# A change to a kernel

A Trainium2 kernel in raw Bass. Each change is traced through the code before it is run; then its result is given, and at the end why.

## The inputs

From the reference program:

~~~python
D_MODEL = 1024
BATCH = 1
SEQ = 256
DEPTH = 1
GRID_W = 64
CTX_LEN = 256
D_MIX = D_MODEL
D_POOL = D_MIX // 2
POOL_WINDOWS = (2, 4, 8, 16)
POOL_GW = D_POOL // len(POOL_WINDOWS)
D_ATTN = D_MIX - D_POOL
NA_HEADS = 8
NA_HEAD_DIM = D_ATTN // NA_HEADS
NA_KH_MAX = 8
NA_KW = 16
D_IN = D_POOL + 3 * D_ATTN
PEER_HEADS = 8
PEER_NKEYS = 128
PEER_N_EXPERTS = PEER_NKEYS * PEER_NKEYS
PEER_TOPK = 16
PEER_DKEY = 256
PEER_TOKEN_BLOCK = 128
N_MOD = 6
EPS = 1e-6
HG_HEADS = 8
HG_DK = 128
HG_DV = 128
HG_WIDTH = HG_HEADS * HG_DK
HG_VWIDTH = HG_HEADS * HG_DV
HG_CHUNK = 64
NSA_HEADS = 16
NSA_KV = 4
NSA_GROUP = NSA_HEADS // NSA_KV
NSA_DH = 64
NSA_WIDTH = NSA_HEADS * NSA_DH
NSA_KVW = NSA_KV * NSA_DH
CMP_LEN = 32
CMP_STRIDE = 16
CMP_HIDDEN = 256
SEL_BLOCK = 64
SEL_TOPK = 16
WINDOW = 512
Q_BLOCK = 64
ROPE_THETA = 500000.0
ROPE_DIM = NSA_DH // 4
D_FF = 4 * D_MODEL
PLE_DIM = 256
NEG = -1e30
N_IN = int(sum(IN_SIZES))
_drawn_inputs = setup_inputs
def setup_inputs(seed=0):
    out = dict(first_inputs(seed))
    for name, value in second_inputs(seed + 1).items():
        if name != "x":
            out[name + "_2"] = value
    return out
def setup_inputs(seed=0):
    import zlib
    import numpy as np
    out = dict(_drawn_inputs(seed))
    spreads = {}
    factors = {'ada_b': 3.403, 'norm1_g': 3.552, 'na_rpb': 8.0, 'cmp_pe_k_2': 8.0, 'norm2_g': 3.219}
    for name, (base, spread) in spreads.items():
        noise = np.random.default_rng([zlib.crc32(name.encode()), seed]).standard_normal(out[name].shape)
        drawn = base * np.exp(spread * noise) if base else spread * noise
        out[name] = jnp.asarray(drawn.astype(out[name].dtype))
    for name, factor in factors.items():
        out[name] = (out[name] * factor).astype(out[name].dtype)
    return out
~~~

## The kernel

This version passes the check below. Parts that the changes do not touch are left out, as marked.

~~~python
from contextlib import ExitStack
import math
import numpy as np
import concourse.bass as bass
from concourse import mybir
P = 128
T = 256
TT = T // P
D = 1024
C = D // P
RING = 4
UNIT = 2048
GRID = 64
KW = 16
NA_H = 8
DH = 64
HP = 16
TOPK = 16
# ... lines 19 to 39 left out
CMP = (T - 32) // 16 + 1
HG_H = 8
# ... lines 42 to 44 left out
NEG = -1e30
# ... lines 46 to 53 left out
UNITS = {}
LATE_GATE = {"gb": 0, "w_out2": 1, "mlp": 2, "ple_gate": 3}
_n = 0
for _name, _count in (("ada", 8), ("w_in", 8), ("band", 1), ("w_out", 4), ("wq", 8)):
    UNITS[_name] = _n
# ... lines 59 to 65 stand in the diff
            continue
        if _t == 1 and _name in LATE_GATE:
            UNITS["late_gate", LATE_GATE[_name]] = _n
            _n += 1
        UNITS[_name, _t] = _n
        _n += _count
# ... lines 72 to 84 left out
for _name, _count in (("ada_b", 48), ("norm1_g", 8), ("norm2_g", 8), ("c", 8), ("c_ctx", 8),
                      ("pool_scale", 4), ("pre_mix", 8), ("pre_mlp", 8), ("lb_logits", 16)):
# ... lines 87 to 92 left out
for _name, _count in (("causal", P), ("cmp_add", 2 * CMP), ("cmp_keep", 2 * CMP), ("rope_cos", T),
                      ("rope_sin", T), ("rope_swap", P), ("level_pack", LEVELS * 32),
                      ("scan_keep", P), ("post_mix", 8), ("post_mlp", 8)):
# ... lines 96 to 99 left out
def constants():
    first = np.zeros((P, 2 * P + GRID + 32), np.float32)
    first[:, 2 * P + GRID:] = np.tile(np.eye(32), (4, 1))
# ... lines 103 to 107 left out
    first[:, 2 * P:2 * P + GRID] = np.tile(np.where(inside, 0.0, NEG), (2, 1))
# ... lines 109 to 132 left out
        half = 1 << level
# ... lines 134 to 139 left out
    for g, w in enumerate((2, 4, 8, 16)):
        lo, hi = np.clip(t - w // 2, 0, T), np.clip(t + w // 2, 0, T)
# ... lines 142 to 145 left out
def build(nc, weights, ada_weights, x, ctx_in, cols_in, rows_in, gnorm_in, const1, const2, rpb, pool_w, keys_in, experts,
          gate_w, pe_t, w2_in, p_t, out):
    with ExitStack() as stack:
        def sb(name, shape, dt=F32):
            return stack.enter_context(nc.sbuf_tensor(name, shape, dt))
        def sem(name):
            return stack.enter_context(nc.semaphore(name))
# ... lines 153 to 163 left out
        ident = c1[:, 0:P]
# ... lines 165 to 172 left out
            def take(self, *shape):
                n = math.prod(shape)
                ap = arena[:, self.at:self.at + n]
                self.at += n
                assert self.at <= ARENA, self.at
                if len(shape) == 2:
                    return ap.rearrange("p (a b) -> p a b", a=shape[0])
                if len(shape) == 3:
                    return ap.rearrange("p (a b c) -> p a b c", a=shape[0], b=shape[1])
                return ap
# ... lines 183 to 252 left out
        pe_cols = a3.take(2, 16)
# ... lines 254 to 259 left out
        vsw = a3.take(2, 512)
        kcvc = a3.take(4, T)
        hi_first = a3.take(D)
        k_across = a3.take(HG_H, P)
        OWN = (a3.at, BUF_AT + 5 * UNIT)
        class Own:
            def __init__(self, t):
                a = Area(OWN[t])
# ... lines 268 to 287 stand in the diff
                self.o_nat = self.side = self.hat3 = flat(self.level_x[0])
                self.hat = flat(self.level_x[1])
                self.o_sq = self.ple = flat(self.cum)
                self.scratch = flat(self.ad)
                self.hid = flat(self.ad)[:, 0:512].rearrange("p (k n) -> p k n", k=2)
# ... lines 293 to 298 left out
                self.k_rot = inner.take(4, P)
# ... lines 300 to 306 stand in the diff
                self.at_stat = a.take(3, 16)
                self.at_pt = (a if t == 0 else Area(OWN[0])).take(self.n_pt, 512)
                self.end = max(self.end, a.at)
        own_of = [Own(t) for t in range(TT)]
        assert own_of[0].end <= OWN[1] - D and own_of[1].end <= ARENA, (own_of[0].end, own_of[1].end)
        banks = stack.enter_context(nc.psum_tensor("bank", [P, 8 * 512], F32))
# ... lines 313 to 315 left out
        filled = [sem(f"bank_filled{b}") for b in range(8)]
        emptied = [sem(f"bank_emptied{b}") for b in range(8)]
# ... lines 318 to 363 left out
        level_ready = sem("level_ready")
# ... lines 365 to 369 left out
        cmp_copied = sem("cmp_copied")
        cmp_in_ready = sem("cmp_in_ready")
# ... lines 372 to 375 left out
        at_neg = sem("at_neg")
# ... lines 377 to 382 stand in the diff
        JOB = {}
        bank_of, turn_of = [], []
        ring_at = {}
        LOW, HIGH = (0, 1, 2, 3), (4, 5, 6, 7)
        def jobs(name, n, ring=LOW):
            JOB[name] = len(bank_of)
            for _ in range(n):
                b = ring[ring_at.get(ring, 0) % len(ring)]
                ring_at[ring] = ring_at.get(ring, 0) + 1
                turn_of.append(bank_of.count(b))
                bank_of.append(b)
# ... lines 394 to 405 left out
        def attention_jobs(name, rounds, between=(), ring=MOST):
# ... lines 407 to 422 left out
        for g in range(SLOTS // GROUP):
            if g in QUERY_AFTER:
                jobs(("wq", *QUERY_AFTER[g]), 1)
            if g in KEY_AFTER:
                jobs(("key", *KEY_AFTER[g]), 1)
        jobs(("x_nat", 0), 2, (4, 5)), jobs("peer", 2, (6, 7))
        jobs("gate2", 2, (2, 3)), jobs(("x_nat", 1), 2, (0, 1))
        def is_packed(t, n):
# ... lines 431 to 437 stand in the diff
            low, high = (LOW, HIGH) if t else ((2, 3, 4, 5), (6, 7))
            jobs(("u_t", t), 2, low), jobs(("hqf", t), 4, low)
            if t == 0:
                jobs(("row", 1), 2, low)
            if t:
                jobs(("h_t", 0), 2, low)
            jobs(("hi_hg", t), 4, low)
            for n in range(8):
# ... lines 446 to 455 stand in the diff
            jobs(("at_sum", t), NSA_H // 2, LAST), jobs(("branch_b", t), 2, high)
            if t:
                jobs(("late_gate", 1), 1, high)
            jobs(("m_t", t), 2, low), jobs(("w_out2", t), 2, high), jobs(("ple", t), 2, high)
            if t == 0:
                jobs(("row", 2), 2, low)
            if t:
                jobs(("late_gate", 2), 1, high)
            jobs(("v_t", t), 2, low), jobs(("up", t), MLP_N, low), jobs(("mlp", t), 2, high)
            if t:
                jobs(("late_gate", 3), 1, high)
                jobs(("h_t", t), 2, low), jobs(("ple_gate", t), 4, high)
        JOB["late_gate", 0] = JOB[("at", 1), "between", 0]
        def counts(*names):
            return {name: n + 1 for n, name in enumerate(names)}
        RES_AT = counts(*(("w_out", t) for t in range(TT)),
                        *((name, 0) for name in ("peer", "gain", "mix")), ("peer", 1), ("gain", 1), ("mlp", 0),
# ... lines 473 to 477 left out
        def bank(j):
            return psum[bank_of[j]]
        def is_filled(eng, j):
            eng.wait_ge(filled[bank_of[j]], turn_of[j] + 1)
        def is_emptied(eng, j):
            eng.wait_ge(emptied[bank_of[j]], turn_of[j] + 1)
# ... lines 484 to 520 left out
        def _(sp):
            sp.dma_start(cols[:], cols_in).then_inc(cols_loaded, 16)
            sp.dma_start(c1[:], const1).then_inc(c1_loaded, 16)
            def first(s):
# ... lines 525 to 540 left out
            sp.dma_start(row, rows_in[0:1, :].broadcast_to([P, D])).then_inc(row_loaded, 16)
            def stay(k):
                sp.dma_start(stay_at[k], weights[N_UNITS + STAY.index(k)]).then_inc(stay_loaded[k], 16)
# ... lines 544 to 567 left out
        def _(pool):
# ... lines 569 to 573 left out
            for a in range(N_ADA):
# ... lines 575 to 582 left out
                if a == LATE_WEIGHED - 1:
                    pool.wait_ge(bias_loaded, 64)
                    pool.wait_ge(c1_loaded, 16)
                    for t in range(TT):
                        flat = bias_of[t].rearrange("p h (i c) -> p (h i) c", c=GRID)
# ... lines 588 to 609 left out
            pool.dma_start(gnorm, gnorm_in.broadcast_to([P, P])).then_inc(const2_loaded, 16)
            pool.dma_start(gw, gate_w).then_inc(const2_loaded, 16)
            pool.dma_start(pt, p_t).then_inc(const2_loaded, 16)
            pool.dma_start(pe_cols, pe_t).then_inc(const2_loaded, 16)
# ... lines 614 to 632 left out
        def _(pe):
            mm = nc.tensor.matmul
            def unit(u):
                pe.wait_ge(loaded[u % RING], 16 * (u // RING + 1))
                return ring[u % RING]
            def pass_previous(ins, u):
                if u:
                    ins.then_inc(passed[(u - 1) % RING], 1)
            def open_job(j):
                if turn_of[j]:
                    pe.wait_ge(emptied[bank_of[j]], turn_of[j])
                return bank(j)
# ... lines 645 to 807 left out
            def na_scores(r):
                pair, t, js = r % 4, r // 4, [JOB["na", "s", 2 * r + par] for par in range(2)]
# ... lines 810 to 853 left out
            def between(r):
# ... lines 855 to 988 left out
            def token_unit(u, b, at, t):
                w = unit(u).rearrange("p (c n) -> p c n", c=C)
                for c in range(C):
                    last = mm(b[:, at:at + 256], act_t[:, c, t * P:t * P + P], w[:, c, :],
                              start=(c == 0), stop=(c == C - 1))
                    if c == 0:
                        pass_previous(last, u)
                return last
            def unit_pair(one, u, j, t):
                b = open_job(j)
                one(u, b, 0, t)
                one(u + 1, b, 256, t).then_inc(filled[bank_of[j]], 1)
# ... lines 1001 to 1022 left out
            def all_emptied(j, n):
                for k in range(n):
                    is_emptied(pe, j + k)
# ... lines 1026 to 1052 left out
            def gain_row(r, name):
                pe.wait_ge(const2_loaded, 6 * 16)
                for half in range(2):
                    j = JOB["row", r] + half
                    b = open_job(j)
                    for m in range(4):
                        at = 4 * half + m
                        last = mm(b[:, m * P:m * P + P], const(name)[:, at:at + 1].broadcast_to([P, P]), ident,
                                  start=True, stop=True)
                    last.then_inc(filled[bank_of[j]], 1)
# ... lines 1063 to 1068 stand in the diff
                pe.wait_ge(hat_ready, HAT_AT["u", t])
                turn("u_t", t, own.hat3)
                all_emptied(JOB["u_t", t], 2)
                for k in range(4):
                    unit_pair(column_unit, UNITS["hq_hf", t] + 2 * k, JOB["hqf", t] + k, t)
# ... lines 1074 to 1081 left out
                for n in range(8):
# ... lines 1083 to 1086 left out
                    if n < 7:
                        pe.wait_ge(level_ready, 8 * t + n + 1)
# ... lines 1089 to 1099 left out
                    for g in range(2):
                        j = JOB["level", t, n] + g
                        b = open_job(j)
                        for m in range(4):
                            h = 4 * g + m
                            for rows, columns in QUADRANTS[n]:
# ... lines 1106 to 1121 stand in the diff
                b = open_job(j)
                for c in range(C):
                    last = mm(b[:, 0:48], act_t[:, c, now], gw[:, c, :], start=(c == 0), stop=(c == C - 1))
                last.then_inc(filled[bank_of[j]], 1)
                for n in range(8):
# ... lines 1127 to 1133 stand in the diff
                    b = open_job(j)
                    for m in range(4):
# ... lines 1136 to 1161 stand in the diff
                for k in range(4):
                    is_emptied(pe, JOB["nsa", t, k])
                for k in range(3):
                    j = JOB["rope", t] + k
                    mm(open_job(j), const("rope_swap"), own.nq[:, 4 * k:4 * k + 4, :] if k < 2 else own.ksw,
                       start=True, stop=True).then_inc(filled[bank_of[j]], 1)
# ... lines 1168 to 1174 stand in the diff
                                  fold, start=True, stop=True)
                last.then_inc(filled[bank_of[j]], 1)
# ... lines 1177 to 1225 left out
                def at_values(r):
# ... lines 1227 to 1232 left out
                    for c in cs:
                        s, g = JOB["at_sum", t] + c, c // 2
                        for branch in range(2):
                            for tile in range(t + 1):
                                m = branch * 2 + tile if t else 2 * (c % 2) + branch
                                for par in range(2):
                                    lo = par * DH
                                    last = mm(bank(s)[lo:lo + DH, 0:P],
                                              vsw[:, branch, tile * 256 + g * DH:tile * 256 + g * DH + DH],
# ... lines 1242 to 1244 left out
                def gb_pair(r):
# ... lines 1246 to 1252 stand in the diff
                if t:
                    late_gate(1)
                pe.wait_ge(merged_ready, MERGED_AT["mix", t])
                turn("m_t", t, own.ga)
                all_emptied(JOB["m_t", t], 2)
# ... lines 1258 to 1267 left out
                if t:
# ... lines 1269 to 1272 left out
                    for k in range(4):
                        j = JOB["ple_gate", t] + k
                        token_unit(UNITS["ple_gate", t] + k, open_job(j), 0, t).then_inc(filled[bank_of[j]], 1)
# ... lines 1276 to 1278 left out
        def _(act):
            fn = nc.scalar.activation
            def square(n, t, src, scratch):
                before = ROOT_AT[n, t] - 1
                act.wait_ge(root, before)
                fn(scratch, src, ACT.Square, accum_out=stat[:, n, 0, t:t + 1]).then_inc(squares, 1)
# ... lines 1285 to 1293 left out
            def evacuate(j, dst, scale=1.0, func=ACT.Copy):
                is_filled(act, j)
                fn(dst, bank(j)[:, :], func, scale=scale).then_inc(emptied[bank_of[j]], 1)
# ... lines 1297 to 1311 left out
            def take_row(k):
                j = JOB["ada_row"] + k
                is_filled(act, j)
                fn(ada_row[:, k * 256:k * 256 + 256], bank(j)[:, 0:256], ACT.Copy).then_inc(emptied[bank_of[j]], 1)
# ... lines 1316 to 1325 left out
            flat2 = lambda ap: ap.rearrange("p a b -> p (a b)")
# ... lines 1327 to 1359 left out
            for r in range(N_NA // 2 + 2):
# ... lines 1361 to 1372 left out
                for n in (2 * r - 2, 2 * r - 1):
                    if 0 <= n < N_NA:
# ... lines 1375 to 1378 left out
                        fn(na_pt[:, n % 4, :], bank(j)[:, :], ACT.Copy).then_inc(emptied[bank_of[j]], 1)
# ... lines 1380 to 1397 left out
            def tile_key(k, t):
                j = JOB["key", k, t]
                is_filled(act, j)
                fn(score[:, t, k * 256:k * 256 + 256], bank(j)[:, 0:256], ACT.Copy).then_inc(emptied[bank_of[j]], 1)
# ... lines 1402 to 1420 left out
            for g in range(SLOTS // GROUP):
# ... lines 1422 to 1425 left out
                for n, part in enumerate(parts):
                    at = slice(part[0], part[-1] + 1)
                    act.wait_ge(dots_ready, part[-1] + 1)
# ... lines 1429 to 1433 left out
                    for k in part:
# ... lines 1435 to 1437 left out
                        fn(diag[:, k % 4, :], ident, ACT.Copy, scale=factors[:, 0, k:k + 1]).then_inc(diag_ready, 1)
# ... lines 1439 to 1459 left out
            def beat(t, n=1):
                if t:
                    return
                for _ in range(n):
                    for g in pairs_at(beats[0]):
                        pair_factors(g)
                    beats[0] += 1
            def next_row(r):
                act.dma_start(row, rows_in[r:r + 1, :].broadcast_to([P, D])).then_inc(row_loaded, 16)
# ... lines 1469 to 1481 left out
            def take_sums(name, t, dst, func=ACT.Copy):
                for half in range(2):
                    evacuate(JOB[name, t] + half, dst[:, half * 512:half * 512 + 512], func=func)
            def first_norm(n, t):
                act.wait_ge(res_ready, RES_AT[{3: "peer", 4: "gain"}[n], t])
                square(n, t, res[:, t, :], own_of[t].scratch)
            def take_late_gate(k):
# ... lines 1489 to 1494 stand in the diff
                    load_root()
# ... lines 1496 to 1512 left out
                for k in range(4):
                    dst, func = (own.hi, ACT.Copy) if k < 2 else (own.hg, ACT.Silu)
                    evacuate(JOB["hi_hg", t] + k, dst[:, (k % 2) * 512:(k % 2) * 512 + 512], func=func)
                    if k == 1:
                        act.wait_ge(hg_pre, t + 1)
                        fn(flat2(own.logf), flat2(own.hk), ACT.Ln).then_inc(hg_log, 1)
                    beat(t, 2)
                for n in range(8):
# ... lines 1521 to 1526 left out
                    else:
                        fn(flat2(x), flat2(x), ACT.Exp).then_inc(level_exp, 1)
                    if n % 2:
                        j, k = JOB["nsa", t, n // 2], n // 2
                        dst = own.nq[:, 4 * k:4 * k + 4, :] if k < 2 else kcvc[:, :, now] if k == 2 else own.ksw
# ... lines 1532 to 1550 left out
                j = JOB["vsw", t]
                is_filled(act, j)
                fn(vsw[:, :, t * 256:t * 256 + 256], bank(j).rearrange("p (b n) -> p b n", b=2), ACT.Copy)\
                    .then_inc(emptied[bank_of[j]], 1)
                j = JOB["gates", t]
# ... lines 1556 to 1584 stand in the diff
                is_filled(act, j)
                fn(cmp_h[:, :, :, own.n0:own.n1], bank(j)[:, 0:4 * 32].rearrange("p (k g n) -> p k g n", k=4, g=NSA_G)
                   [:, :, :, 0:own.n1 - own.n0], ACT.Gelu_apprx_tanh).then_inc(emptied[bank_of[j]], 1)
# ... lines 1588 to 1621 left out
                def at_copy(n):
# ... lines 1623 to 1626 left out
                    fn(own.at_pt[:, n % own.n_pt, :], bank(j)[:, :], ACT.Copy).then_inc(emptied[bank_of[j]], 1)
                def at_sum(c):
                    j = JOB["at_sum", t] + c
                    is_filled(act, j)
                    fn(own.yb_t[:, c, :], bank(j)[:, 0:P], ACT.Copy).then_inc(emptied[bank_of[j]], 1)
                for r in range(AT_ROUNDS[t] + 1 + t):
# ... lines 1633 to 1637 left out
                        if 0 <= n < items:
                            at_copy(n)
# ... lines 1640 to 1647 stand in the diff
                        at_sum(2 * r - 2)
                        at_sum(2 * r - 1)
# ... lines 1650 to 1655 stand in the diff
                load_root()
                take_sums("w_out2", t, own.side)
                for half in range(2):
                    is_emptied(act, JOB["w_out2", t] + half)
                square(5, t, own.side, own.gb)
# ... lines 1661 to 1671 left out
                for k in range(MLP_N):
# ... lines 1673 to 1680 left out
                    if (t, k) == (0, MLP_N - 4):
                        act.wait_ge(freed1[ROW1_BUF], len(range(ROW1_BUF, SLOTS, N_BUF1)))
                        act.dma_start(row1, rows_in[0:1, :].broadcast_to([P, D])).then_inc(row1_loaded, 16)
# ... lines 1684 to 1695 left out
                if t:
# ... lines 1697 to 1699 left out
                    last_gate, first = own_of[0].side, own_of[0]
                    for k in range(4):
                        is_emptied(act, JOB["late_gate", k])
                    fn(last_gate, last_gate, ACT.Sigmoid).then_inc(gate_ready, 1)
                    act.wait_ge(merged_ready, MERGED_AT["ple", 0])
                    square(8, 0, first.ple, first.gb)
                    def last_square(k):
                        at = slice(k * 256, k * 256 + 256)
                        act.wait_ge(merged_ready, MERGED_AT["ple", t] + k)
                        fn(own.gb[:, at], own.ple[:, at], ACT.Square, accum_out=ostat[:, 0, k:k + 1]).then_inc(part_squares, 1)
                    for k in range(4):
                        j = JOB["ple_gate", t] + k
                        is_filled(act, j)
                        fn(own.side[:, k * 256:k * 256 + 256], bank(j)[:, 0:256], ACT.Sigmoid).then_inc(emptied[bank_of[j]], 1)
# ... lines 1714 to 1719 left out
                    fn(stat[:, 8, 1, 1:2], ostat[:, 0, 3:4], ACT.Sqrt, scale=1.0 / D, bias=ostat[:, 1, 1:2]).then_inc(root, 1)
# ... lines 1721 to 1724 left out
        def _(dve):
# ... lines 1726 to 1731 left out
            def flat(ap):
                return ap.rearrange("p a b -> p (a b)")
# ... lines 1734 to 1737 left out
            def weigh(n):
# ... lines 1739 to 1741 left out
                dst = weighted[:, n % 4, :]
# ... lines 1743 to 1790 left out
            def evacuate(j, dst):
                is_filled(dve, j)
                v.tensor_copy(dst, bank(j)[:, :]).then_inc(emptied[bank_of[j]], 1)
            def add_out(t):
# ... lines 1795 to 1803 left out
                v.tensor_tensor(res[:, t, :], res[:, t, :], scratch, ALU.add).then_inc(res_ready, 1)
            def out_hat(t):
                v.tensor_scalar(hat_of_tile[t], res[:, t, :], inverse_root(2, t), None, ALU.mult).then_inc(hat_ready, 1)
            def add_peer():
                for half in range(2):
# ... lines 1809 to 1811 left out
                    v.tensor_tensor(res[:, 0, at], res[:, 0, at], bank(j), ALU.add).then_inc(emptied[bank_of[j]], 1)
# ... lines 1813 to 1898 left out
            def rank(c, step):
# ... lines 1900 to 1904 left out
                pair = TOPK * TOPK
# ... lines 1906 to 2010 left out
            def beat(t, n=1):
                if t:
                    return
                for _ in range(n):
                    for g in pairs_at(beats[0]):
                        pair_share(g)
                    beats[0] += 1
# ... lines 2018 to 2053 left out
            def add_normed(n, t, src, r, scratch):
                link(norm_gained(n, r, t, scratch, src))
                v.tensor_tensor(res[:, t, :], res[:, t, :], scratch, ALU.add).then_inc(res_ready, 1)
            def hat_of(n, t, dst):
                v.tensor_scalar(dst, res[:, t, :], inverse_root(n, t), None, ALU.mult).then_inc(hat_ready, 1)
            def level_exponent(own, t, n):
# ... lines 2060 to 2083 left out
                else:
                    v.tensor_copy(xv[:, :, 0, :], cv[:, :, 0, :])
                    v.tensor_tensor(xv[:, :, 1, :], cv[:, :, 1, :], total[0], ALU.add).then_inc(level_arg, 1)
            def level_scale(own, t, n):
                half = 1 << n
                dve.wait_ge(level_exp, 8 * t + n + 1)
                if n == 7:
                    x, by = (k_across, own.hk) if t == 0 else (own.level_x[1], own.hq)
                    v.tensor_tensor(flat(x), flat(x), flat(by), ALU.mult).then_inc(level_ready, 1)
# ... lines 2093 to 2096 left out
                v.tensor_tensor(xv[:, :, 1, :], xv[:, :, 1, :], qv[:, :, 1, :], ALU.mult).then_inc(level_ready, 1)
            level_pack = const("level_pack").rearrange("p (l t) -> p l t", l=LEVELS).bitcast(I32)
            def level_take(own, t, n):
# ... lines 2100 to 2104 left out
                v.copy_predicated(own.pack, mask.unsqueeze(1).broadcast_to([P, HG_H, 32]),
                                  bank(j)[:, 0:HG_H * 32].rearrange("p (h t) -> p h t", h=HG_H)).then_inc(emptied[bank_of[j]], 1)
# ... lines 2107 to 2109 left out
            def first_norms(t):
# ... lines 2111 to 2115 left out
                else:
# ... lines 2117 to 2123 left out
                    v.tensor_tensor(res[:, 1, :], res[:, 1, :], summed, ALU.add).then_inc(res_ready, 1)
                norm_gained(3, 0, t, res[:, t, :], res[:, t, :]).then_inc(res_ready, 1)
# ... lines 2126 to 2131 stand in the diff
                    first_norms(0)
# ... lines 2133 to 2138 left out
                hq, hk = own.hq, own.hk
# ... lines 2140 to 2161 left out
                for n in range(8):
# ... lines 2163 to 2166 left out
                    beat(t)
                    level_scale(own, t, n)
# ... lines 2169 to 2176 stand in the diff
                some = slice(8 * t, 8 * t + 8)
                o3 = lambda ap: ap.rearrange("p (a b) -> p a b", b=P)
                if t == 0:
                    link(v.memset(own.cmp_in.rearrange("p k (l g n) -> p (k l g) n", l=16, g=NSA_G)[:, :, 7:8], 0.0))
                link(v.tensor_tensor(own.o_sq, own.o_nat, own.o_nat, ALU.mult))
                link(v.tensor_reduce(ostat[:, 0, some], o3(own.o_sq), AX.X, ALU.add))
                v.tensor_scalar(ostat[:, 1, some], ostat[:, 0, some], 1.0 / P, EPS, ALU.mult, ALU.add).then_inc(ovar, 1)
                beat(t)
                dve.wait_ge(oroot, t + 1)
                link(v.reciprocal(ostat[:, 3, some], ostat[:, 2, some]))
                link(v.tensor_tensor(o3(own.o_nat), o3(own.o_nat), ostat[:, 3, some].unsqueeze(2).broadcast_to([P, 8, P]),
# ... lines 2188 to 2201 stand in the diff
                    dst, src = (own.q_rot[:, 4 * k:4 * k + 4, :], own.nq[:, 4 * k:4 * k + 4, :]) if k < 2 else \
                        (own.k_rot, own.ksw)
# ... lines 2204 to 2206 left out
                    link(v.tensor_tensor(dst, src, cos, ALU.mult))
# ... lines 2208 to 2219 left out
                add = const("cmp_add")[:, t * CMP:t * CMP + CMP].unsqueeze(1).broadcast_to(wide)
# ... lines 2221 to 2227 left out
                v.tensor_tensor(s3, s3, st[0].unsqueeze(2).broadcast_to(wide), ALU.add).then_inc(cmp_arg, 1)
                beat(t)
                dve.wait_ge(cmp_exp, t + 1)
                link(v.tensor_reduce(st[1], s3, AX.X, ALU.add))
                link(v.reciprocal(st[2], st[1]))
                link(v.tensor_tensor(st[3], st[2], own.gates[:, 0:NSA_H], ALU.mult))
                link(v.tensor_tensor(s3, s3, keep, ALU.mult))
                v.tensor_tensor(cmp_p.rearrange("p (h n) -> p h n", h=NSA_H)[:, :, 0:CMP], s3,
# ... lines 2236 to 2242 stand in the diff
                width = P * (t + 1)
                items, per = 2 * AT_ROUNDS[t], 2 if t else 4
                heads_gate = own.gates[:, NSA_H:3 * NSA_H].rearrange("p (b g m r) -> p g r m b", b=2, g=NSA_G, m=2)
# ... lines 2246 to 2252 left out
                def at_normalise(k):
# ... lines 2254 to 2261 left out
                    else:
# ... lines 2263 to 2265 left out
                        last = v.tensor_tensor(pv, pv, st[:, 12:16].unsqueeze(2).broadcast_to([P, per, P]), ALU.mult)
                    last.then_inc(at_norm, 1)
                at_max(0)
                for k in range(items):
                    beat(t, 2)
                    if k + 1 < items:
# ... lines 2272 to 2279 stand in the diff
                    is_emptied(dve, JOB["branch_b", t] + k)
                v.tensor_tensor(own.ga, own.ga, own.gb, ALU.add).then_inc(merged_ready, 1)
# ... lines 2282 to 2295 left out
                first = own_of[0]
# ... lines 2297 to 2299 left out
                v.tensor_tensor(first.ple, first.ple, first.side, ALU.mult).then_inc(merged_ready, 1)
# ... lines 2301 to 2309 left out
                v.tensor_scalar(ostat[:, 1, 1:2], ostat[:, 1, 0:1], 1.0 / D, EPS, ALU.mult, ALU.add).then_inc(rest_ready, 1)
                inverse = inverse_root(8, t)
                for k in range(2):
                    at = slice(k * 512, k * 512 + 512)
                    link(v.scalar_tensor_tensor(own.hat[:, at], own.ple[:, at], inverse, row[:, at], ALU.mult, ALU.mult))
                    v.tensor_tensor(res[:, t, at], res[:, t, at], own.hat[:, at], ALU.add).then_inc(res_ready, 1)
# ... lines 2316 to 2318 left out
def column_units(w):
    return [w[:, n:n + 256].reshape(C, P, 256).transpose(1, 0, 2).reshape(P, UNIT) for n in range(0, w.shape[1], 256)]
# ... lines 2321 to 2329 left out
def kernel(**inputs):
# ... lines 2331 to 2335 left out
    first, second, band = constants()
# ... lines 2337 to 2342 left out
    part = lambda name, n: w2[:, at[name]:at[name] + n]
    def compress_units(w):
        w = w.reshape(2, 16, DH, 256).transpose(0, 2, 1, 3).reshape(P, 16 * 256)
        return [w[:, :UNIT], w[:, UNIT:]]
    ada_units = column_units(ada)
    stages = {
        "ada": ada_units[:ADA_ROW], "w_in": [column_units(a["w_in"][0])[k] for k in W_IN_ORDER],
        "band": [band], "w_out": row_units_of(a["w_out"][0]),
        "wq": column_units(a["peer_wq"][0]),
    }
    block = {
# ... lines 2354 to 2361 stand in the diff
        "ple": row_units_of(a["w_ple_2"][0]), "ple_gate": row_units_of(a["w_ple_gate_2"][0]),
    }
    stages.update({(name, t): units for name, units in block.items() for t in range(TT)})
    stages["ple_gate", 1] = column_units(a["w_ple_gate_2"][0])
    stages.update({("late_gate", k): [unit] for k, unit in enumerate(column_units(a["w_ple_gate_2"][0]))})
# ... lines 2367 to 2405 left out
~~~

## The check

Each version is built for the chip and then run in the instruction-level simulator with its race detector on. The run must end, and the outputs must be finite and agree with the reference within bounds. A version can fail by a data race, a semaphore race, a deadlock, NaN or inf, wrong values, a read of memory that it has not written, or a refusal by the build. The simulator fills memory that was never written with NaN and refuses most reads of bytes that still belong to an earlier tile.

## Change 1, to the kernel above

~~~diff
--- before.py
+++ after.py
@@ -59,7 +59,7 @@
     _n += _count - (len(STAY) if _name == "wq" else 0)
 QUERY_UNIT = {k: UNITS["wq"] + k - sum(s < k for s in STAY) for k in range(8) if k not in STAY}
 for _t in range(TT):
-    for _name, _count in (("hq_hf", 8), ("hi_hg", 8), ("nsa", 8), ("vs_vw", 2), ("ga", 4), ("wk1", 2), ("wv1", 2),
+    for _name, _count in (("hq_hf", 8), ("hi_hg", 8), ("nsa", 8), ("vs_vw", 2), ("ga_cmp", 8),
                           ("branch_a", 4), ("gb", 4), ("branch_b", 4), ("w_out2", 4),
                           ("ple", 1), ("mlp", 32), ("ple_gate", 4)):
         if _t == 0 and _name == "ple_gate":
@@ -268,20 +268,19 @@
                 self.hqf = a.take(16, P)
                 self.hq, self.hk = self.hqf[:, 0:8, :], self.hqf[:, 8:16, :]
                 self.ya_t, self.yb_t, self.q_rot = self.hq, self.hq, self.hk
-                self.hi = a.take(D) if t else hi_first
+                self.hi = hi_first
                 self.hg = a.take(D)
                 self.gb = self.hg
                 self.nq = a.take(8, P) if t else act_t[:, :, P:T]
                 self.ksw = a.take(4, P)
                 self.ga = a.take(D)
                 self.gates = a.take(48)
+                own_cmp = a.take(2, 16 * 32) if t else None
                 later = a.at
                 self.level_x = [a.take(HG_H, P), a.take(HG_H, P)]
                 self.cum = a.take(HG_H, P)
                 self.ad = a.take(HG_H, P)
                 self.pack = a.take(HG_H, 32)
-                if t:
-                    self.ax = a.take(HG_H, P)
                 self.end = a.at
                 flat = lambda ap: ap.rearrange("p a b -> p (a b)")
                 self.logf = self.level_x[0]
@@ -300,7 +299,7 @@
                 assert inner.at <= a.at
                 self.n0, self.n1 = (0, 7) if t == 0 else (7, CMP)
                 self.cols = NSA_G * (self.n1 - self.n0)
-                self.cmp_in = a.take(2, 16 * 32)
+                self.cmp_in = own_cmp if t else a.take(2, 16 * 32)
                 self.cmp_s = a.take(NSA_H * CMP)
                 self.cmp_pt = self.cmp_rows = a.take(512)
                 self.cmp_stat = a.take(4 * NSA_H)
@@ -377,6 +376,7 @@
         at_norm = sem("at_norm")
         merged_ready = sem("merged_ready")
         gate_ready = sem("gate_ready")
+        gb_ready = sem("gb_ready")
         part_squares = sem("part_squares")
         rest_ready = sem("rest_ready")
         stored = sem("stored")
@@ -431,7 +431,7 @@
             return n not in QUADRANTS
         def level_banks(t, n):
             return 1 if is_packed(t, n) else 2
-        GB_AT = ((1, 2), (2, 5))
+        GB_AT = ((1, 2), (1, 3, 5, 7))
         AT_ROUNDS = (NSA_G, NSA_H // 2)
         AT_FROM = (0, 2 * NSA_G)
         for t in range(TT):
@@ -446,10 +446,14 @@
                 if n % 2 == 0:
                     jobs(("nsa", t, n // 2), 1, low)
                 jobs(("level", t, n), level_banks(t, n), low)
-            if t:
-                jobs("across", 2, low)
-            jobs(("vsw", t), 1, low), jobs(("gates", t), 1, low), jobs(("o", t), 2, low), jobs(("ga", t), 2, low)
-            jobs(("cmp_row", t), 2, low), jobs(("ya_t", t), 2, low), jobs(("rope", t), 3, low)
+            jobs(("vsw", t), 1, low), jobs(("gates", t), 1, low), jobs(("o", t), 2, low)
+            if t == 0:
+                jobs("k_turned", 2, low), jobs(("ga", t, 0), 1, low), jobs(("cmp_row", t, 0), 1, low)
+                jobs(("ga", t, 1), 1, low), jobs("state", 2, low), jobs(("cmp_row", t, 1), 1, low)
+            else:
+                for k in range(2):
+                    jobs(("ga", t, k), 1, low), jobs(("cmp_row", t, k), 1, low)
+            jobs(("ya_t", t), 2, low), jobs(("rope", t), 3, low)
             jobs(("cmp_hid", t), 1, low), jobs(("cmp_out", t), 2, low), jobs(("cmp_s", t), 1, low)
             jobs(("branch_a", t), 2, high), jobs(("cmp_t", t), 1, low)
             attention_jobs(("at", t), AT_ROUNDS[t], (0,) * t + GB_AT[t], MOST if t else low)
@@ -1063,6 +1067,23 @@
             def late_gate(k):
                 j = JOB["late_gate", k]
                 token_unit(UNITS["late_gate", k], open_job(j), 0, 0).then_inc(filled[bank_of[j]], 1)
+            def turn_first_keys():
+                for g in range(2):
+                    j = JOB["k_turned"] + g
+                    b = open_job(j)
+                    for m in range(4):
+                        last = nc.tensor.transpose(b[:, m * P:m * P + P], k_across[:, 4 * g + m, :], ident)
+                    last.then_inc(filled[bank_of[j]], 1)
+            def first_state():
+                keys_turned = own_of[0].hk
+                all_emptied(JOB["k_turned"], 2)
+                for g in range(2):
+                    j = JOB["state"] + g
+                    b = open_job(j)
+                    for m in range(4):
+                        h = 4 * g + m
+                        last = mm(b[:, m * P:m * P + P], keys_turned[:, h, :], hi_first[:, h * P:h * P + P], start=True, stop=True)
+                    last.then_inc(filled[bank_of[j]], 1)
             def second_block(t):
                 own, now = own_of[t], slice(t * P, t * P + P)
                 of_act = lambda i: act_t[:, i, now]
@@ -1106,16 +1127,6 @@
                                 last = mm(b[rows, m * P + columns.start:m * P + columns.stop], x[:, h, rows],
                                           x[:, h, columns], start=True, stop=True)
                         last.then_inc(filled[bank_of[j]], 1)
-                if t:
-                    pe.wait_ge(level_ready, 16)
-                    for g in range(2):
-                        j = JOB["across"] + g
-                        b = open_job(j)
-                        for m in range(4):
-                            h = 4 * g + m
-                            last = mm(b[:, m * P:m * P + P], k_across[:, h, :], own.level_x[1][:, h, :],
-                                      start=True, stop=True)
-                        last.then_inc(filled[bank_of[j]], 1)
                 unit_pair(token_unit, UNITS["vs_vw", t], JOB["vsw", t], t)
                 pe.wait_ge(const2_loaded, 6 * 16)
                 j = JOB["gates", t]
@@ -1127,7 +1138,8 @@
                     all_emptied(JOB["level", t, n], level_banks(t, n))
                 pe.wait_ge(pack_placed, t + 1)
                 if t:
-                    all_emptied(JOB["across"], 2)
+                    all_emptied(JOB["state"], 2)
+                pe.wait_ge(level_ready, 8 * t + 8)
                 all_emptied(JOB["hi_hg", t], 4)
                 for g in range(2):
                     j = JOB["o", t] + g
@@ -1136,26 +1148,33 @@
                         h = 4 * g + m
                         o = b[:, m * P:m * P + P]
                         if t:
-                            mm(o, own.ax[:, h, :], hi_first[:, h * P:h * P + P], start=True, stop=False)
+                            mm(o, own.level_x[1][:, h, :], k_across[:, h, :], start=True, stop=False)
                         last = mm(o, own.ad[:, h, :], own.hi[:, h * P:h * P + P], start=(t == 0), stop=True)
                     last.then_inc(filled[bank_of[j]], 1)
-                for k in range(2):
-                    unit_pair(token_unit, UNITS["ga", t] + 2 * k, JOB["ga", t] + k, t)
+                if t == 0:
+                    turn_first_keys()
                 cols, few = own.cols, slice(own.n0, own.n1)
                 for kv in range(2):
-                    name = ("wk1", "wv1")[kv]
-                    j = JOB["cmp_row", t] + kv
-                    b = open_job(j)
-                    pe.wait_ge(cmp_in_ready, 2 * t + kv + 1)
+                    jg, j = JOB["ga", t, kv], JOB["cmp_row", t, kv]
+                    bg = open_job(jg)
                     for k in range(2):
-                        w = unit(UNITS[name, t] + k).rearrange("p (l n) -> p l n", l=8)
+                        u = UNITS["ga_cmp", t] + 4 * kv + 2 * k
+                        last = token_unit(u, bg, 256 * k, t)
+                        if k == 0:
+                            if (t, kv) == (0, 1):
+                                first_state()
+                            b = open_job(j)
+                            pe.wait_ge(cmp_in_ready, 2 * t + kv + 1)
+                        else:
+                            last.then_inc(filled[bank_of[jg]], 1)
+                        w = unit(u + 1).rearrange("p (l n) -> p l n", l=8)
                         for l in range(8):
                             lo = 32 * (l % 4)
                             last = mm(b[lo:lo + 32, 0:256], own.cmp_in[:, kv, (8 * k + l) * 32:(8 * k + l) * 32 + 32],
                                       w[:, l, :], start=(k == 0 and l < 4), stop=(k == 1 and l >= 4),
                                       skip_group_check=True)
                             if l == 0:
-                                pass_previous(last, UNITS[name, t] + k)
+                                pass_previous(last, u + 1)
                     last.then_inc(filled[bank_of[j]], 1)
                 pe.wait_ge(ya_ready, t + 1)
                 turn("ya_t", t, own.o_nat)
@@ -1168,7 +1187,7 @@
                 j = JOB["cmp_hid", t]
                 b = open_job(j)
                 for kv in range(2):
-                    is_emptied(pe, JOB["cmp_row", t] + kv)
+                    is_emptied(pe, JOB["cmp_row", t, kv])
                     for m in range(2):
                         at = (2 * kv + m) * 32
                         last = mm(b[:, at:at + 32], own.cmp_rows[:, kv * 256 + m * P:kv * 256 + m * P + P],
@@ -1246,7 +1265,11 @@
                     if t and r == 0:
                         late_gate(0)
                     if r in GB_AT[t]:
-                        unit_pair(token_unit, UNITS["gb", t] + 2 * GB_AT[t].index(r), JOB[name, "between", r], t)
+                        j, i = JOB[name, "between", r], GB_AT[t].index(r)
+                        if t:
+                            token_unit(UNITS["gb", t] + i, open_job(j), 0, t).then_inc(filled[bank_of[j]], 1)
+                        else:
+                            unit_pair(token_unit, UNITS["gb", t] + 2 * i, j, t)
                 attention(AT_ROUNDS[t], 1 + t, at_scores, at_transposes, at_values, gb_pair)
                 all_emptied(JOB["at_sum", t], NSA_H // 2)
                 tile_rows("branch_b", 4, t, lambda i: own.yb_t[:, i, :])
@@ -1489,6 +1512,17 @@
                 j = JOB["late_gate", k]
                 is_filled(act, j)
                 fn(own_of[0].side[:, k * 256:k * 256 + 256], bank(j)[:, 0:256], ACT.Copy).then_inc(emptied[bank_of[j]], 1)
+            def copy_blocks(t):
+                own = own_of[t]
+                for first in range(t + 1):
+                    is_emptied(act, JOB["nsa", first, 2])
+                for kv in range(2):
+                    for a in range(2):
+                        for b in range(2):
+                            src = kcvc[a * DH:a * DH + DH, 2 * kv:2 * kv + 2, 16 * own.n0 + 16 * b:16 * own.n1 + 16 * b]
+                            dst = own.cmp_in[b * DH:b * DH + DH, kv].rearrange("p (l c a n) -> p a l c n", l=16, c=2, a=2)
+                            last = fn(dst[:, a, :, :, 0:own.n1 - own.n0], src.rearrange("p c (n l) -> p l c n", l=16), ACT.Copy)
+                    last.then_inc(cmp_copied, 1)
             def second_block(t):
                 own, now = own_of[t], slice(t * P, t * P + P)
                 if t == 0:
@@ -1556,29 +1590,27 @@
                 is_filled(act, j)
                 fn(own.gates, bank(j)[:, 0:48], ACT.Sigmoid).then_inc(emptied[bank_of[j]], 1)
                 beat(t, 2)
+                if t:
+                    copy_blocks(t)
                 take_sums("o", t, own.o_nat)
+                if t == 0:
+                    for g in range(2):
+                        evacuate(JOB["k_turned"] + g, flat2(own.hk[:, 4 * g:4 * g + 4, :]))
                 beat(t)
                 act.wait_ge(ovar, t + 1)
                 fn(ostat[:, 2, 8 * t:8 * t + 8], ostat[:, 1, 8 * t:8 * t + 8], ACT.Sqrt).then_inc(oroot, 1)
-                is_emptied(act, JOB["nsa", t, 2])
-                if t:
-                    is_emptied(act, JOB["nsa", 0, 2])
+                if t == 0:
+                    copy_blocks(t)
+                beat(t, 2)
                 for kv in range(2):
-                    for a in range(2):
-                        for b in range(2):
-                            src = kcvc[a * DH:a * DH + DH, 2 * kv:2 * kv + 2, 16 * own.n0 + 16 * b:16 * own.n1 + 16 * b]
-                            dst = own.cmp_in[b * DH:b * DH + DH, kv].rearrange("p (l c a n) -> p a l c n", l=16, c=2, a=2)
-                            last = fn(dst[:, a, :, :, 0:own.n1 - own.n0], src.rearrange("p c (n l) -> p l c n", l=16), ACT.Copy)
-                    last.then_inc(cmp_copied, 1)
-                beat(t, 2)
-                for half in range(2):
-                    evacuate(JOB["ga", t] + half, own.ga[:, half * 512:half * 512 + 512], func=ACT.Sigmoid)
-                    beat(t, 1 + half)
-                for kv in range(2):
-                    j = JOB["cmp_row", t] + kv
+                    evacuate(JOB["ga", t, kv], own.ga[:, kv * 512:kv * 512 + 512], func=ACT.Sigmoid)
+                    if (t, kv) == (0, 1):
+                        for g in range(2):
+                            evacuate(JOB["state"] + g, flat2(k_across[:, 4 * g:4 * g + 4, :]))
+                    j = JOB["cmp_row", t, kv]
                     is_filled(act, j)
                     fn(own.cmp_rows[:, kv * 256:kv * 256 + 256], bank(j)[:, 0:256], ACT.Copy).then_inc(emptied[bank_of[j]], 1)
-                    beat(t)
+                    beat(t, 2 + kv)
                 j = JOB["ya_t", t]
                 evacuate(j, flat2(own.ya_t[:, 0:4, :]))
                 j = JOB["cmp_hid", t]
@@ -1640,8 +1672,12 @@
                     if t and r == 0:
                         take_late_gate(0)
                     if r in GB_AT[t]:
-                        i = GB_AT[t].index(r)
-                        evacuate(JOB[name, "between", r], own.gb[:, i * 512:i * 512 + 512], func=ACT.Sigmoid)
+                        i, j = GB_AT[t].index(r), JOB[name, "between", r]
+                        if t:
+                            is_filled(act, j)
+                            fn(own.gb[:, i * 256:i * 256 + 256], bank(j)[:, 0:256], ACT.Copy).then_inc(emptied[bank_of[j]], 1)
+                        else:
+                            evacuate(j, own.gb[:, i * 512:i * 512 + 512], func=ACT.Sigmoid)
                     if t and r >= 2:
                         at_sum(r - 2)
                     if t == 0 and r >= 1:
@@ -1650,6 +1686,9 @@
                 beat(t, 4)
                 beat(t, 4)
                 if t:
+                    for k in GB_AT[t]:
+                        is_emptied(act, JOB[name, "between", k])
+                    fn(own.gb, own.gb, ACT.Sigmoid).then_inc(gb_ready, 1)
                     take_late_gate(1)
                 take_turned("m_t", t)
                 beat(t, 4)
@@ -2126,6 +2165,12 @@
                 if t == 0:
                     early_dots(1)
                 hat_of(4, t, own_of[t].hat3)
+            def add_positions(t):
+                for kv in range(2):
+                    dve.wait_ge(cmp_copied, 2 * t + kv + 1)
+                    ci = own_of[t].cmp_in[:, kv, :].rearrange("p (l n) -> p l n", l=16)
+                    v.tensor_tensor(ci, ci, pe_cols[:, kv, :].unsqueeze(2).broadcast_to([P, 16, 32]), ALU.add)\
+                        .then_inc(cmp_in_ready, 1)
             def second_block(t):
                 own, now = own_of[t], slice(t * P, t * P + P)
                 if t == 0:
@@ -2169,8 +2214,7 @@
                     beat(t)
                 level_take(own, t, 7)
                 if t:
-                    for g in range(2):
-                        evacuate(JOB["across"] + g, flat(own.ax[:, 4 * g:4 * g + 4, :]))
+                    add_positions(t)
                 beat(t, 3)
                 for k in range(2):
                     is_emptied(dve, JOB["o", t] + k)
@@ -2188,14 +2232,14 @@
                                      ALU.mult))
                 link(v.tensor_tensor(o3(own.o_nat), o3(own.o_nat), gnorm.unsqueeze(1).broadcast_to([P, 8, P]), ALU.mult))
                 v.tensor_tensor(own.o_nat, own.o_nat, own.hg, ALU.mult).then_inc(ya_ready, 1)
-                for kv in range(2):
-                    dve.wait_ge(cmp_copied, 2 * t + kv + 1)
-                    ci = own.cmp_in[:, kv, :].rearrange("p (l n) -> p l n", l=16)
-                    v.tensor_tensor(ci, ci, pe_cols[:, kv, :].unsqueeze(2).broadcast_to([P, 16, 32]), ALU.add)\
-                        .then_inc(cmp_in_ready, 1)
+                if t == 0:
+                    add_positions(t)
                 beat(t, 4)
                 evacuate(JOB["ya_t", t] + 1, flat(own.ya_t[:, 4:8, :]))
                 four = [P, 4, P]
+                if t == 0:
+                    for g in range(2):
+                        is_emptied(dve, JOB["state"] + g)
                 cos, sin = (const(n)[:, now].unsqueeze(1).broadcast_to(four) for n in ("rope_cos", "rope_sin"))
                 for k in range(3):
                     j = JOB["rope", t] + k
@@ -2236,7 +2280,7 @@
                                 st[3].unsqueeze(2).broadcast_to(wide), ALU.mult).then_inc(cmp_ready, 1)
                 beat(t, 2)
                 for k in range(2):
-                    is_emptied(dve, JOB["ga", t] + k)
+                    is_emptied(dve, JOB["ga", t, k])
                 times_branch("branch_a", t, own.ga)
                 beat(t)
                 name = ("at", t)
@@ -2272,8 +2316,11 @@
                         at_max(k + 1)
                     at_normalise(k)
                 beat(t, 4)
-                for k in GB_AT[t]:
-                    is_emptied(dve, JOB[name, "between", k])
+                if t:
+                    dve.wait_ge(gb_ready, 1)
+                else:
+                    for k in GB_AT[t]:
+                        is_emptied(dve, JOB[name, "between", k])
                 beat(t, 4)
                 times_branch("branch_b", t, own.gb)
                 for k in range(2):
@@ -2354,8 +2401,8 @@
         "hq_hf": column_units(part("hq", 2048)), "hi_hg": column_units(part("hi", 2048)),
         "nsa": column_units(part("nq", 1024)) + [column_units(part(n, 256))[0] for n in ("kc", "vc", "ks", "kw")],
         "vs_vw": [column_units(part(n, 256))[0] for n in ("vs", "vw")],
-        "ga": column_units(part("ga", 1024)), "gb": column_units(part("gb", 1024)),
-        "wk1": compress_units(a["cmp_wk1_2"][0]), "wv1": compress_units(a["cmp_wv1_2"][0]),
+        "ga_cmp": [unit for pair in zip(column_units(part("ga", 1024)), compress_units(a["cmp_wk1_2"][0])
+                                        + compress_units(a["cmp_wv1_2"][0])) for unit in pair], "gb": column_units(part("gb", 1024)),
         "branch_a": row_units_of(a["w_branch_a_2"][0]), "branch_b": row_units_of(a["w_branch_b_2"][0]),
         "w_out2": row_units_of(a["w_out_2"][0]),
         "mlp": staggered(column_units(a["w_up_2"][0]), row_units_of(a["w_down_2"][0])),
~~~

### Trace

1. Hunks in order.
 - Units: `ga`, `wk1`, `wv1` become `ga_cmp` (8).
 - Layout: tile 1's `hi` becomes `hi_first`, `own_cmp` is added before `later`, and `ax` goes. Tile 1's `cmp_in` becomes `own_cmp`.
 - New semaphore `gb_ready`; `GB_AT[1]` becomes (1,3,5,7).
 - Jobs: `across` goes; `k_turned` and `state` come in at t=0; `ga` and `cmp_row` are split per index.
 - PE: `turn_first_keys` and `first_state` are added, the `across` block is removed, `level_ready` is awaited before `o`, `ga` and compression are interleaved, and `gb` goes by single units for t=1.
 - ACT: `copy_blocks` is hoisted for t=1, `k_turned` and `state` are evacuated, and `gb` is copied raw and then put through Sigmoid.
 - DVE: `add_positions` comes earlier for t=1; waits on `state`, `ga` and `gb_ready` change.
 - Host: the stages are interleaved.

2. Unit numbering. Removed 4+2+2 = 8, added 8. The zip gives ga0, wk1_0, ga1, wk1_1, ga2, wv1_0, ga3, wv1_1. PE uses `u = UNITS["ga_cmp", t] + 4 * kv + 2 * k`: kv=0 takes 0,1,2,3 and kv=1 takes 4,5,6,7. Even units are gate columns, written at `256 * k` of job kv and evacuated to `own.ga[:, kv*512:...]`. `pass_previous(last, u + 1)` and the one in `token_unit` cover every unit once, in ring order.

3. Tile 1 layout. Before: hqf 2048, hi 1024, hg, nq, ksw, ga, gates. Now hi is gone and `own_cmp` of 2·512 = 1024 stands just before `later`, so `later` is unchanged. The first end falls by the 1024 of `ax`, and the later takes fall by the 1024 of `cmp_in`. Tile 0 takes the same sizes as before, so its map is unchanged.

4. Does lowering tile 1's `cmp_s` and `cmp_rows` put a write over live level data? The exact base sits in omitted lines. `cmp_rows` is written after `act.wait_ge(ovar, t + 1)` and after `is_filled` of `cmp_row`, which PE issues behind the `o` matmuls reading `ad` and `level_x[1]`. DVE has read `o_sq` by `ovar`. `cmp_s` follows later still in the job order. No printed overlap is live.

5. Early `copy_blocks(1)` writes `own_cmp` while level data is live. `own_cmp` lies below `later`, apart from `level_x`, `cum` and `ad`, so those are safe. Are all its elements written? n0=7 and n1=CMP=15 give 8 columns; with l=16, c=2, a=2 and both halves b, the 512 elements per kv are full. Tokens run from 112 to 255, and `for first in range(t + 1)` waits for both tiles' evacuations. Tile 0 has 7 columns and keeps its memset of column 7.

6. Can the moved `add_positions(1)` deadlock? DVE waits for `cmp_copied` 3 and 4 after `level_take(own, t, 7)`. ACT reaches `copy_blocks` after the `gates` evacuation, and PE's `vsw` and `gates` need only banks emptied earlier. PE's `o` waits come after those. Nothing printed before that copy waits for DVE's later work.

7. State algebra. Before: `ax` = k_across^T·level_x, then ax^T·hi_first. Now the transpose gives keys [token, dk], and `mm(..., keys_turned[:, h, :], hi_first[...])` gives k·hi, [dk, dv]. Then `mm(o, own.level_x[1][:, h, :], k_across[:, h, :])` gives level^T·state. The product is only reassociated. `start=True, stop=False` followed by `start=(t == 0)` accumulates at t=1.

8. Is `k_across` finished before the transpose? DVE's n=7 product on `k_across` and `hk` increments `level_ready` to 8, and PE now has `pe.wait_ge(level_ready, 8 * t + 8)`. That product is the last DVE read of `hk` printed, so ACT's overwrite of `hk`, reached through PE's fill, is ordered. For t=1 the value 16 replaces the wait in the removed `across` block. The other removed wait, on `across`, is replaced by `all_emptied(JOB["state"], 2)`.

9. `hk` is also `q_rot`. DVE writes `q_rot` in rope, and `first_state` reads the same bytes, so its reads must be done by then. New code: `is_emptied(dve, JOB["state"] + g)` for both; ACT evacuates state only after PE filled it, so the reads are done. ACT overwrites `k_across` after the same fill, behind the transposes.

10. `hi_first` is rewritten for tile 1 by ACT after `is_filled` of `hi_hg` 1. The Trainium skill's TensorE page says matmuls complete in program order, so that fill follows tile 0's state and `o` reads.

11. Banks at t=0, four in the ring, numbered from o0: o 0,1; k_turned 2,3; ga0 0; cmp_row0 1; ga1 2; state 3,0; cmp_row1 1. PE opens in exactly this order. ga1, state and cmp_row1 hold four different banks, so the half-finished ga1 and cmp_row groups are not cleared by another's start; the PSUM page of the Trainium skill makes the clear per bank and quadrant. ga1's second half starts after its first has ended, on disjoint columns.

12. Progress there. ACT order: o, k_turned, oroot, copies, ga0, cmp_row0, ga1, state, cmp_row1. ga0's second unit now lies behind `cmp_in_ready`; DVE reaches `add_positions(0)` after `oroot`, with no beat between them. state and cmp_row1 need ga0 and cmp_row0 emptied, which ACT does first. For state at kv=1, ACT waits on ga1 fill, which PE issues after the state matmuls; the state banks need only k_turned's second bank and ga0, both already emptied. No cycle. Beats: 2+(1+2)+(1+1)=7 before, 2+2+3=7 now.

13. `gb` at t=1. Rounds 1,3,5,7 lie within 8; ACT's range(10) reaches them. Each takes one unit into columns 0:256, and ACT copies to `i * 256`. Does the in-place Sigmoid read unfinished copies? `for k in GB_AT[t]: is_emptied(act, ...)` closes it, then `gb_ready` 1 gates DVE's `times_branch`. `gb` shares bytes with `hg`, last read at `ya_ready`, which PE waited on before these gates. The body of `attention_jobs` is left out; the printed rounds use the same between mechanism as before.

14. Operands: transposes go SBUF to PSUM, ACT reads PSUM, DVE adds in SBUF; GpSimd is given no PSUM operand. Renamed jobs match in every printed use, including `cmp_hid`'s wait.

15. Weighing. No printed access is unordered and no count falls short. The riskiest is the reuse of `hk` for the turned keys, closed by the `level_ready` wait and by DVE's wait on `state`; next come the interleaved banks. The residue is in omitted lines such as the attention order at round 7. The forecast is a pass.

Verdict before the run: it passes the check (chance of passing: 84 in 100).

### Result

The version passed the check. It also gave the right result on a Trainium2 chip.

## Why change 1 passed

A near version deadlocked:

~~~text
DeadlockException: Deadlock detected!
simulate(): machine quiescent with 17 timeline(s) still parked — deadlock:
  core 0 I-10937: parked on SemWait { wait: SyncWait { sync_type: semaphore, id: 104, ant_name: Some("unit_passed0"), wait_mode: sem_ge_reg, wait_value: None, wait_reg: Some("SP_SP___fori_106_i_snap_109") }, receive_overhead_ns: 0 }
  core 0 I-3471: parked on SemWait { wait: SyncWait { sync_type: semaphore, id: 118, ant_name: Some("bank_emptied2"), wait_mode: sem_ge_imm, wait_value: Some(33), wait_reg: None }, receive_overhead_ns: 12 }
[cut]
~~~

From that version to this one:

~~~diff
--- before.py
+++ after.py
@@ -449,5 +449,6 @@
             jobs(("vsw", t), 1, low), jobs(("gates", t), 1, low), jobs(("o", t), 2, low)
             if t == 0:
-                jobs("k_turned", 2, low), jobs(("ga", t), 2, low), jobs("state", 2, low), jobs(("cmp_row", t), 2, low)
+                jobs("k_turned", 2, low), jobs(("ga", t, 0), 1, low), jobs(("cmp_row", t, 0), 1, low)
+                jobs(("ga", t, 1), 1, low), jobs("state", 2, low), jobs(("cmp_row", t, 1), 1, low)
             else:
                 for k in range(2):
@@ -470,6 +471,4 @@
                 jobs(("h_t", t), 2, low), jobs(("ple_gate", t), 4, high)
         JOB["late_gate", 0] = JOB[("at", 1), "between", 0]
-        for k in range(2):
-            JOB["ga", 0, k], JOB["cmp_row", 0, k] = JOB["ga", 0] + k, JOB["cmp_row", 0] + k
         def counts(*names):
             return {name: n + 1 for n, name in enumerate(names)}
~~~

The interleaving could most easily have broken at the half-finished gate. PE opens `bg = open_job(jg)`, runs one unit, then calls `b = open_job(j)` for `cmp_row`; only after that does the second unit reach `last.then_inc(filled[bank_of[jg]], 1)`. By the code's own rule, `open_job` waits until the bank's previous job is emptied, so `cmp_row` must not follow its own `ga` in one bank.

The four-bank `low` ring is dealt in job order. Labelled relative to `o` at 0,1, the passing list gives k_turned 2,3, ga0 0, cmp_row0 1, ga1 2, state 3,0, cmp_row1 1. At kv=1 the open gate, state and row occupy 2, 3, 0 and 1.

The near version's list, `jobs(("ga", t), 2, low), jobs("state", 2, low), jobs(("cmp_row", t), 2, low)`, gives ga 0,1, state 2,3, cmp_row 0,1. Row 0 then waits for ga0 to be emptied, while ga0's fill stands behind that wait on PE itself. I-3471, parked on `bank_emptied2` at 33, is likely that wait, though the message names no job; I-10937, on `unit_passed0`, is likely the weight loader behind it.

The trace in hindsight. The forecast was right. Steps 11 and 12 decided it: the banks recount as stated in relative labels, PE opens in job order, and no wait closes a cycle. The beat count of 7 on both sides, the 1024-element layout shifts and columns 7 to 14 from tokens 112 to 255 also recount. Step 11 treats the four distinct banks mainly as protection from a clear; the near run shows that they also prevent PE waiting on itself. Steps 4 and 13 rested partly on left-out lines, the tile base and the body of `attention_jobs`; the pass settles both for the simulator, and the right chip result agrees.

To carry over. When a loop is changed to open a second PSUM job before the first is filled, deal the bank ring by hand in job order and check that no job opened meanwhile gets the unfinished job's bank.
